# Half-major evacuation order for the RWKV chunk groups on the Activation and Vector engines, with matching semaphore counts

A Trainium2 kernel in raw Bass, reviewed for correctness before it was run.

## The reference

~~~python
import functools
import jax, jax.numpy as jnp
from jax import lax
import numpy as np
D_MODEL = 1024
BATCH = 1
SEQ = 1024
DEPTH = 1
DEC_BATCH = 8
DEC_SEQ = 1
PAST_LEN = 8192
PAGE_SIZE = 128
MIX_WIDTH = D_MODEL
HEAD_DIM = 64
RWKV_WIDTH = MIX_WIDTH // 2
RWKV_HEADS = RWKV_WIDTH // HEAD_DIM
RWKV_DECAY_LORA = 64
RWKV_A_LORA = 64
RWKV_GATE_LORA = 128
RWKV_GN_EPS = 64e-5
SWA_WIDTH = MIX_WIDTH - RWKV_WIDTH
SWA_HEADS = SWA_WIDTH // HEAD_DIM
SWA_KV_HEADS = 2
SWA_GROUP = SWA_HEADS // SWA_KV_HEADS
WINDOW = 128
ROPE_THETA = 10000.0
ATTN_SCALE = HEAD_DIM ** -0.5
D_FF = 2816
CONV_WIDTH = 3
NORM_EPS = 1e-6
MASK_VALUE = -1e30
RWKV_SIZES = (RWKV_WIDTH, RWKV_WIDTH, RWKV_WIDTH, RWKV_DECAY_LORA, RWKV_A_LORA, RWKV_GATE_LORA)
RWKV_COLS = sum(RWKV_SIZES)
SWA_SIZES = (SWA_WIDTH, SWA_KV_HEADS * HEAD_DIM, SWA_KV_HEADS * HEAD_DIM)
PROJ_COLS = RWKV_COLS + sum(SWA_SIZES)
kernel_name = 'hymba_rwkv7_swa_sink_convffn_step'
def _offsets(sizes):
    return [int(s) for s in np.cumsum(sizes)[:-1]]
def _rmsnorm(x, g):
    xf = x.astype(jnp.float32)
    y = xf * lax.rsqrt(jnp.mean(xf * xf, axis=-1, keepdims=True) + NORM_EPS)
    return (y * g.astype(jnp.float32)).astype(x.dtype)
def _rope(x, pos):
    half = HEAD_DIM // 2
    inv = ROPE_THETA ** (-jnp.arange(half, dtype=jnp.float32) / half)
    ang = pos.astype(jnp.float32)[:, None] * inv[None, :]
    cos = jnp.cos(ang)[None, :, None, :]
    sin = jnp.sin(ang)[None, :, None, :]
    x1 = x[..., :half].astype(jnp.float32)
    x2 = x[..., half:].astype(jnp.float32)
    return jnp.concatenate([x1 * cos - x2 * sin, x2 * cos + x1 * sin], axis=-1).astype(x.dtype)
def _wkv_scan(r, w, k, v, kk, a, S0):
    def step(S, inp):
        r_t, w_t, k_t, v_t, kk_t, a_t = inp
        sa = jnp.einsum('bhvk,bhk->bhv', S, -kk_t)
        S = (S * w_t[:, :, None, :] + sa[..., None] * (kk_t * a_t)[:, :, None, :]
             + v_t[..., None] * k_t[:, :, None, :])
        return S, jnp.einsum('bhvk,bhk->bhv', S, r_t)
    xs = tuple(jnp.swapaxes(t, 0, 1) for t in (r, w, k, v, kk, a))
    S_T, o = lax.scan(step, S0, xs)
    return S_T, jnp.swapaxes(o, 0, 1)
def _rwkv7(p, prev_row, S0, P):
    B, T, _ = p.shape
    f32 = jnp.float32
    prev = jnp.concatenate([prev_row[:, None, :].astype(p.dtype), p[:, :-1]], axis=1)
    xm = p + (prev - p) * P['rwkv_mu']
    r, k, v, wd, ad, gd = jnp.split(xm, _offsets(RWKV_SIZES), axis=-1)
    w_log = -jax.nn.softplus(-(P['rwkv_w0'] + jnp.tanh(wd) @ P['rwkv_w_up']).astype(f32)) - 0.5
    decay = jnp.exp(-jnp.exp(w_log))
    a = jax.nn.sigmoid((P['rwkv_a0'] + ad @ P['rwkv_a_up']).astype(f32))
    g = (jax.nn.sigmoid(gd) @ P['rwkv_g_up']).astype(f32)
    heads = lambda t: t.reshape(B, T, RWKV_HEADS, HEAD_DIM)
    kf = k.astype(f32)
    kk = heads(kf * P['rwkv_k_k'].astype(f32))
    kk = kk / jnp.maximum(jnp.sqrt(jnp.sum(kk * kk, axis=-1, keepdims=True)), 1e-12)
    kf = heads(kf * (1.0 + (a - 1.0) * P['rwkv_k_a'].astype(f32)))
    rf, vf, a, decay = heads(r.astype(f32)), heads(v.astype(f32)), heads(a), heads(decay)
    S_T, o = _wkv_scan(rf, decay, kf, vf, kk, a, S0.astype(f32))
    mu = jnp.mean(o, axis=-1, keepdims=True)
    var = jnp.mean(jnp.square(o - mu), axis=-1, keepdims=True)
    o = ((o - mu) * lax.rsqrt(var + RWKV_GN_EPS)).reshape(B, T, RWKV_WIDTH)
    o = o * P['rwkv_ln_w'].astype(f32) + P['rwkv_ln_b'].astype(f32)
    bonus = (jnp.sum(rf * kf * P['rwkv_r_k'].astype(f32), axis=-1, keepdims=True) * vf).reshape(B, T, RWKV_WIDTH)
    out = ((o + bonus) * g).astype(p.dtype)
    return out, S_T.astype(S0.dtype), p[:, -1]
def _sink_attention(q, k, v, qpos, kpos, sinks):
    s = jnp.einsum('...qkgd,...skd->...kgqs', q, k, preferred_element_type=jnp.float32) * ATTN_SCALE
    diff = qpos[..., :, None] - kpos[..., None, :]
    valid = (diff >= 0) & (diff < WINDOW) & (kpos[..., None, :] >= 0)
    s = jnp.where(valid[..., None, None, :, :], s, MASK_VALUE)
    sink = sinks.astype(jnp.float32).reshape(SWA_KV_HEADS, SWA_GROUP)[:, :, None, None]
    m = jnp.maximum(jnp.max(s, axis=-1, keepdims=True), sink)
    e = jnp.exp(s - m)
    prob = e / (jnp.sum(e, axis=-1, keepdims=True) + jnp.exp(sink - m))
    return jnp.einsum('...kgqs,...skd->...qkgd', prob.astype(v.dtype), v)
def _swa_prompt(q, k, v, sinks):
    B, T, _, _ = q.shape
    nb = T // WINDOW
    qb = q.reshape(B, nb, WINDOW, SWA_KV_HEADS, SWA_GROUP, HEAD_DIM)
    kb = k.reshape(B, nb, WINDOW, SWA_KV_HEADS, HEAD_DIM)
    vb = v.reshape(B, nb, WINDOW, SWA_KV_HEADS, HEAD_DIM)
    pad = ((0, 0), (1, 0), (0, 0), (0, 0), (0, 0))
    kc = jnp.concatenate([jnp.pad(kb[:, :-1], pad), kb], axis=2)
    vc = jnp.concatenate([jnp.pad(vb[:, :-1], pad), vb], axis=2)
    qpos = jnp.arange(T, dtype=jnp.int32).reshape(nb, WINDOW)
    kpos = qpos[:, :1] - WINDOW + jnp.arange(2 * WINDOW, dtype=jnp.int32)[None, :]
    o = _sink_attention(qb, kc, vc, qpos, kpos, sinks)
    keep = min(WINDOW, T)
    return o.reshape(B, T, SWA_WIDTH), k[:, -keep:], v[:, -keep:]
def _swa_sample(q, k, v, sinks, cache_k, cache_v):
    B, T, _, _ = q.shape
    L = cache_k.shape[1]
    kc = jnp.concatenate([cache_k.astype(k.dtype), k], axis=1)
    vc = jnp.concatenate([cache_v.astype(v.dtype), v], axis=1)
    kpos = PAST_LEN - L + jnp.arange(L + T, dtype=jnp.int32)
    qpos = PAST_LEN + jnp.arange(T, dtype=jnp.int32)
    o = _sink_attention(q.reshape(B, T, SWA_KV_HEADS, SWA_GROUP, HEAD_DIM), kc, vc, qpos, kpos, sinks)
    return o.reshape(B, T, SWA_WIDTH), kc[:, -L:], vc[:, -L:]
def _conv_ffn(h, conv_prev, P):
    T = h.shape[1]
    u = h @ P['ffn_w_up']
    ext = jnp.concatenate([conv_prev.astype(u.dtype), u], axis=1)
    z = P['ffn_conv_b']
    for j in range(CONV_WIDTH):
        z = z + ext[:, j:j + T] * P['ffn_conv_w'][j]
    za, zb = jnp.split(z, 2, axis=-1)
    return (jax.nn.silu(za) * zb) @ P['ffn_w_down'], ext[:, T:]
def _layer(x, c, pos, wkv0, shift0, conv0, attend, P):
    B, T, _ = x.shape
    mod = jax.nn.silu(c) @ P['w_ada'] + P['b_ada']
    sh1, sc1, g1, sh2, sc2, g2 = jnp.split(mod[:, None, :], 6, axis=-1)
    h = _rmsnorm(x, P['norm_pre_mix']) * (1.0 + sc1) + sh1
    proj = h @ P['w_in']
    p_rwkv, q, k, v = jnp.split(proj, _offsets((RWKV_COLS,) + SWA_SIZES), axis=-1)
    y_rwkv, wkv_T, shift_T = _rwkv7(p_rwkv, shift0, wkv0, P)
    q = _rope(q.reshape(B, T, SWA_HEADS, HEAD_DIM), pos)
    k = _rope(k.reshape(B, T, SWA_KV_HEADS, HEAD_DIM), pos)
    v = v.reshape(B, T, SWA_KV_HEADS, HEAD_DIM)
    y_swa, kbuf, vbuf = attend(q, k, v, P['swa_sinks'])
    mix = jnp.concatenate([y_rwkv, y_swa], axis=-1) @ P['w_out']
    x = x + g1 * _rmsnorm(mix, P['norm_post_mix'])
    h2 = _rmsnorm(x, P['norm_pre_ffn']) * (1.0 + sc2) + sh2
    ff, conv_T = _conv_ffn(h2, conv0, P)
    x = x + g2 * _rmsnorm(ff, P['norm_post_ffn'])
    return x, (wkv_T, shift_T, kbuf, vbuf, conv_T)
def setup_inputs(seed: int = 0) -> dict:
    key = jax.random.key(seed)
    ks = iter(jax.random.split(key, 48))
    L = DEPTH
    win = min(WINDOW, PAST_LEN)
    def nrm(shape, scale=1.0):
        return jax.random.normal(next(ks), shape, jnp.float32) * scale
    def unif(shape, lo, hi):
        return jax.random.uniform(next(ks), shape, jnp.float32, lo, hi)
    return {
        'x_prompt': nrm((BATCH, SEQ, D_MODEL)),
        'x_sample': nrm((DEC_BATCH, DEC_SEQ, D_MODEL)),
        'state_rwkv_wkv': nrm((L, DEC_BATCH, RWKV_HEADS, HEAD_DIM, HEAD_DIM), 0.3),
        'state_rwkv_shift': nrm((L, DEC_BATCH, RWKV_COLS)),
        'cache_swa_k': nrm((L, DEC_BATCH, win, SWA_KV_HEADS, HEAD_DIM)),
        'cache_swa_v': nrm((L, DEC_BATCH, win, SWA_KV_HEADS, HEAD_DIM)),
        'state_ffn_conv': nrm((L, DEC_BATCH, CONV_WIDTH - 1, 2 * D_FF)),
        'c_prompt': nrm((BATCH, D_MODEL)),
        'c_sample': nrm((DEC_BATCH, D_MODEL)),
        'w_ada': nrm((L, D_MODEL, 6 * D_MODEL), 0.5 * D_MODEL ** -0.5),
        'b_ada': nrm((L, 6 * D_MODEL), 0.01),
        'norm_pre_mix': 1.0 + nrm((L, D_MODEL), 0.05),
        'norm_post_mix': 1.0 + nrm((L, D_MODEL), 0.05),
        'norm_pre_ffn': 1.0 + nrm((L, D_MODEL), 0.05),
        'norm_post_ffn': 1.0 + nrm((L, D_MODEL), 0.05),
        'w_in': nrm((L, D_MODEL, PROJ_COLS), D_MODEL ** -0.5),
        'rwkv_mu': unif((L, RWKV_COLS), 0.0, 1.0),
        'rwkv_w0': unif((L, RWKV_WIDTH), -5.0, -1.0),
        'rwkv_w_up': nrm((L, RWKV_DECAY_LORA, RWKV_WIDTH), RWKV_DECAY_LORA ** -0.5),
        'rwkv_a0': nrm((L, RWKV_WIDTH), 0.1),
        'rwkv_a_up': nrm((L, RWKV_A_LORA, RWKV_WIDTH), RWKV_A_LORA ** -0.5),
        'rwkv_g_up': nrm((L, RWKV_GATE_LORA, RWKV_WIDTH), RWKV_GATE_LORA ** -0.5),
        'rwkv_k_k': 0.85 + nrm((L, RWKV_WIDTH), 0.05),
        'rwkv_k_a': 1.0 + nrm((L, RWKV_WIDTH), 0.05),
        'rwkv_r_k': nrm((L, RWKV_HEADS, HEAD_DIM), 0.1),
        'rwkv_ln_w': 1.0 + nrm((L, RWKV_WIDTH), 0.05),
        'rwkv_ln_b': nrm((L, RWKV_WIDTH), 0.01),
        'swa_sinks': nrm((L, SWA_HEADS), 0.5),
        'w_out': nrm((L, MIX_WIDTH, D_MODEL), MIX_WIDTH ** -0.5),
        'ffn_w_up': nrm((L, D_MODEL, 2 * D_FF), D_MODEL ** -0.5),
        'ffn_conv_w': nrm((L, CONV_WIDTH, 2 * D_FF), CONV_WIDTH ** -0.5),
        'ffn_conv_b': nrm((L, 2 * D_FF), 0.01),
        'ffn_w_down': nrm((L, D_FF, D_MODEL), D_FF ** -0.5),
    }
def reference(x_prompt, x_sample, state_rwkv_wkv, state_rwkv_shift, cache_swa_k, cache_swa_v,
              state_ffn_conv, c_prompt, c_sample, w_ada, b_ada, norm_pre_mix, norm_post_mix,
              norm_pre_ffn, norm_post_ffn, w_in, rwkv_mu, rwkv_w0, rwkv_w_up, rwkv_a0, rwkv_a_up,
              rwkv_g_up, rwkv_k_k, rwkv_k_a, rwkv_r_k, rwkv_ln_w, rwkv_ln_b, swa_sinks, w_out,
              ffn_w_up, ffn_conv_w, ffn_conv_b, ffn_w_down):
    B, T = x_prompt.shape[0], x_prompt.shape[1]
    Td = x_sample.shape[1]
    dt = x_prompt.dtype
    pos_p = jnp.arange(T, dtype=jnp.int32)
    pos_s = PAST_LEN + jnp.arange(Td, dtype=jnp.int32)
    yp, ys = x_prompt, x_sample
    new_p, new_s = [], []
    for l in range(DEPTH):
        P = dict(w_ada=w_ada[l], b_ada=b_ada[l], norm_pre_mix=norm_pre_mix[l],
                 norm_post_mix=norm_post_mix[l], norm_pre_ffn=norm_pre_ffn[l],
                 norm_post_ffn=norm_post_ffn[l], w_in=w_in[l], rwkv_mu=rwkv_mu[l],
                 rwkv_w0=rwkv_w0[l], rwkv_w_up=rwkv_w_up[l], rwkv_a0=rwkv_a0[l],
                 rwkv_a_up=rwkv_a_up[l], rwkv_g_up=rwkv_g_up[l], rwkv_k_k=rwkv_k_k[l],
                 rwkv_k_a=rwkv_k_a[l], rwkv_r_k=rwkv_r_k[l], rwkv_ln_w=rwkv_ln_w[l],
                 rwkv_ln_b=rwkv_ln_b[l], swa_sinks=swa_sinks[l], w_out=w_out[l],
                 ffn_w_up=ffn_w_up[l], ffn_conv_w=ffn_conv_w[l], ffn_conv_b=ffn_conv_b[l],
                 ffn_w_down=ffn_w_down[l])
        yp, st_p = _layer(yp, c_prompt, pos_p,
                          jnp.zeros((B, RWKV_HEADS, HEAD_DIM, HEAD_DIM), dt),
                          jnp.zeros((B, RWKV_COLS), dt),
                          jnp.zeros((B, CONV_WIDTH - 1, 2 * D_FF), dt),
                          _swa_prompt, P)
        ys, st_s = _layer(ys, c_sample, pos_s, state_rwkv_wkv[l], state_rwkv_shift[l],
                          state_ffn_conv[l],
                          functools.partial(_swa_sample, cache_k=cache_swa_k[l], cache_v=cache_swa_v[l]),
                          P)
        new_p.append(st_p)
        new_s.append(st_s)
    wkv_p, shift_p, k_p, v_p, conv_p = [jnp.stack(a) for a in zip(*new_p)]
    wkv_s, shift_s, k_s, v_s, conv_s = [jnp.stack(a) for a in zip(*new_s)]
    return (yp, ys, wkv_p, shift_p, k_p, v_p, conv_p, wkv_s, shift_s, k_s, v_s, conv_s)
_drawn_inputs = setup_inputs
def setup_inputs(seed=0):
    import zlib
    import numpy as np
    out = dict(_drawn_inputs(seed))
    spreads = {}
    factors = {'norm_post_mix': 3.951,
     'norm_post_ffn': 3.874,
     'rwkv_ln_w': 4.051,
     'rwkv_ln_b': 27.116,
     'swa_sinks': 8.0,
     'ffn_conv_b': 8.0}
    for name, (base, spread) in spreads.items():
        noise = np.random.default_rng([zlib.crc32(name.encode()), seed]).standard_normal(out[name].shape)
        drawn = base * np.exp(spread * noise) if base else spread * noise
        out[name] = __import__('jax').numpy.asarray(drawn.astype(out[name].dtype))
    for name, factor in factors.items():
        out[name] = (out[name] * factor).astype(out[name].dtype)
    return out
~~~

## The kernel before

This version passed the check below.

Parts that the change does not touch are left out, as marked.

~~~python
from contextlib import ExitStack
import numpy as np
import concourse.bass as bass
from concourse import mybir
F32 = mybir.dt.float32
F32R = mybir.dt.float32r
U32 = mybir.dt.uint32
ALU = mybir.AluOpType
ACT = mybir.ActivationFunctionType
AX = mybir.AxisListType
P = 128
D = 1024
KD = D // P
T = 1024
NS = 8
N = T + NS
SL = N // 3
HD = 64
RW = 512
NJ = RW // P
RC = 14
PC = 20
FF = 2816
FC = FF // P
CW = 3
C = 64
NCH = T // C
NT = T // P
PW = N + 2
PO = 2
KAPPA = float(np.exp(np.float32(-0.5)))
NORM_EPS = 1e-6
GN_EPS = 64e-5
MASKED = -1e30
NORM_FLOOR = 1e-24
SCALE = HD ** -0.5
LEVELS = (2, 4, 8, 16, 32)
CONSTS = [("ident", P), ("swap", P), ("headsum", P), ("ones", P), ("cumsum", 2 * P),
          ("after", C), ("upto", C), ("eye", C), ("window", 2 * P)]
PARAMS = [("b_ada", 48), ("norm_pre_mix", 8), ("norm_post_mix", 8), ("norm_pre_ffn", 8),
# ... lines 41 to 49 left out
CONST_AT, CONST_N = columns(CONSTS)
PARAM_AT, PARAM_N = columns(PARAMS)
def build_program(nc, io):
    ctx = ExitStack()
    with ctx:
        base = (nc.sbuf_base + 63) // 64 * 64
        end = nc.sbuf_base + nc.sbuf_bytes_remaining
        def sb(name, shape, dt, off):
            size = int(np.prod(shape[1:])) * 4
            assert base + off + size <= end, (name, off, size, end - base)
            return nc.alloc_sbuf_tensor_at(name, shape, dt, offset=base + off)
        def place(names, at):
            out = []
            for name, shape, dt in names:
                out.append(sb(name, shape, dt, at))
                at += (int(np.prod(shape[1:])) * 4 + 31) // 32 * 32
            return out, at
        def sem(name):
            return ctx.enter_context(nc.semaphore(name))
        (cst, lvl, par, mod, cT, cTs, shift_st, tail_shift, conv_add, lora, g_up, gs1, gs2, gate, Pc, eps,
         sc_mod), at = place([
            ("cst", [P, CONST_N], F32), ("lvl", [P, 2 * (len(LEVELS) + 1), C], U32), ("par", [P, PARAM_N], F32),
            ("mod", [P, 48, 9], F32), ("cT", [P, KD, 9], F32), ("cTs", [P, KD, 9], F32),
            ("shift_st", [P, RC, NS], F32), ("tail_shift", [P, RC, NS + 1], F32),
# ... lines 74 to 94 left out
        NU = 18
        (UNI, AB, BB, KB, WO, SMP), FB = place([
            ("UNI", [P, NU, NCH, C], F32), ("AB", [P, NCH, P], F32), ("BB", [P, NCH, P], F32), ("KB", [P, NCH, P], F32),
            ("WO", [P, NJ, C], F32), ("SMP", [P, NJ, 6, NS], F32)], REM)
        (Alpha, R, Aff, Beta, Tm, aTm, W1, bTm, NbT, Yc, kTm, TT, NkT, vTm, _, _, Ein, St) = (
            UNI[:, n] for n in range(NU))
        ALPHA_R_AFF, BETA_T, A_W1, B_NBT = UNI[:, 0:3], UNI[:, 3:5], UNI[:, 5:7], UNI[:, 7:9]
        TB = UNI[:, 14:16].rearrange("p n u c -> p (n u c)").rearrange("p (u s) -> p u s", s=P)
# ... lines 103 to 123 left out
        x1_dram = nc.dram_tensor("x1_dram", [P, KD, N], F32).ap()
        scr_a = nc.dram_tensor("scr_a", [6, NS, RW], F32).ap()
        scr_o = nc.dram_tensor("scr_o", [NS, 8, 2, 32], F32).ap()
# ... lines 127 to 131 left out
        ps = ctx.enter_context(nc.psum_tensor("ps", [P, 8, 512], F32))
        def const(name):
            a, b = CONST_AT[name]
            return cst[:, a:b]
        def param(name, n):
            return par[:, PARAM_AT[name][0] + n:PARAM_AT[name][0] + n + 1]
        def params(name):
            return par[:, PARAM_AT[name][0]:PARAM_AT[name][1]]
        def slices(ap):
            return ap.rearrange("p (s t) -> p s t", s=3)
        def three(bank_set):
            return ps[:, 3 * bank_set:3 * bank_set + 3, 0:SL]
        def col(first, n):
            return par[:, bass.ds(n + first, 1)]
        def at_chunk(t, n):
            return t[:, bass.ds(n, 1), :].rearrange("p o c -> p (o c)")
        def one(ap, index):
            return ap[bass.ds(index, 1)].rearrange("o p n -> (o p) n")
        sqA = [PT[:, 0, 0:N], PT[:, 1, 0:N]]
        sqA_sum = PT[:, 2, 0:N]
        ones, ident, bones = const("ones"), const("ident"), const("headsum")
        dve_step, act_step = sem("dve_step"), sem("act_step")
        consts_in, small_out = sem("consts_in"), sem("small_out")
        x_in = [sem(f"x_in{i}") for i in range(4)]
        raw_in = [sem(f"raw_in{i}") for i in range(4)]
        zeros_set, silu_c, ada_used, mod_ready = sem("zeros_set"), sem("silu_c"), sem("ada_used"), sem("mod_ready")
        sq_ready, sumsq_ready, std_ready = sem("sq_ready"), sem("sumsq_ready"), sem("std_ready")
        sq_used = sem("sq_used")
        h_ready, h_hi, h_lo = sem("h_ready"), sem("h_hi"), sem("h_lo")
        w_hi, w_lo = sem("w_hi"), sem("w_lo")
        proj_ready, proj_out = sem("proj_ready"), sem("proj_out")
        S = {}
        LAST_LEVEL = len(LEVELS) - 1
        GROUPS = [("M", "aT"), ("MT", "NbT", "bT"), ("MkT", "NkT", "kT")]
        for n in range(len(LEVELS)):
            GROUPS += [(f"Y{n}",), (f"Z{n}",) if n < LAST_LEVEL else ("W1",), (f"ZT{n}",)]
        GROUPS += [("G", "H"), ("A", "RG"), ("E",), ("O",)]
        FIRST_BANK = {0: (0, 2), 1: (4, 0), 2: (4, 0), len(GROUPS) - 4: (0, 2), len(GROUPS) - 3: (0, 2),
                      len(GROUPS) - 2: (0, 1), len(GROUPS) - 1: (2, 3)}
        for n in range(3, len(GROUPS) - 4):
            FIRST_BANK[n] = (2 * n - 2) % 4, (2 * n - 1) % 4
        STEPS = [x for group in GROUPS for x in group]
        GROUP_OF = {x: n for n, group in enumerate(GROUPS) for x in group}
        ON_ACT = {"aT", "bT", "kT", "W1", "H", "E", "O"} | {f"Y{n}" for n in range(len(LEVELS))}
        dve_steps = [x for x in STEPS if x not in ON_ACT]
        act_steps = [x for x in STEPS if x in ON_ACT]
        def evacuated(name, pair, half):
            order = act_steps if name in ON_ACT else dve_steps
            return s("unit_act" if name in ON_ACT else "unit_dve"), (pair * len(order) + order.index(name)) * 2 + half + 1
        def computed(name, pair, half):
            return s("unit_mm"), (pair * len(GROUPS) + GROUP_OF[name]) * 2 + half + 1
        def y_copies(pair, level, half):
            return (pair * len(LEVELS) + level) * 2 + half + 1
        def t_copies(pair, level, half):
            return (pair * (len(LEVELS) + 1) + level) * 2 + half + 1
        WIDTH = {1: 1, 2: 2, 3: 4}
        def banks_of(group, half):
            first = FIRST_BANK[group][half]
            return range(first, first + WIDTH[len(GROUPS[group])])
        def results(name, half):
            n, x = GROUP_OF[name], GROUPS[GROUP_OF[name]].index(name)
            b = banks_of(n, half)
            all_of = ps[:, b[0]:b[-1] + 1, :].rearrange("p b (c s) -> p (b c) s", s=len(b) * C)
            return all_of[:, :, x * C:(x + 1) * C]
        def before_in(bank, group, half):
            for back in range(1, 2 * len(GROUPS) + 1):
                g = group * 2 + half - back
                n, h = g // 2 % len(GROUPS), g % 2
                if bank in banks_of(n, h):
                    return n, h, g < 0
            return None
        EARLY = {"ZT0": ["decay"], "ZT1": ["rate"], "ZT2": ["log"], "ZT3": ["norm"], "ZT4": ["kk", "bonus"]}
        SAMPLE_STEPS = 5
        LATE = {0: "cum", 2: "alpha", 4: "beta", 6: "kappa", 8: "values"}
        def overlapped(chain, prep):
            order = []
            if not chain:
                first = [piece for pieces in EARLY.values() for piece in pieces]
                for n, piece in enumerate(first):
                    order.append((piece, None))
                    if n < SAMPLE_STEPS:
                        order.append(("sample", n))
            for c in range(NCH):
                if prep and c in LATE:
                    order.append((LATE[c], None))
                if chain:
                    order.append(("chain", c))
            if prep:
                order.append(("ends", None))
            return order
        def s(name):
            if name not in S:
                S[name] = sem(name)
            return S[name]
        JOBS = 2 * FC + KD * (FC // 2)
        block = ctx.enter_context(nc.Block())
        ADA_A, ADA_B = 16, 32
        @block.sync
        def _(sp):
# ... lines 231 to 296 left out
            def tile(src, slot, count):
                if count is not None:
                    sp.wait_ge(s("w3_lo"), count)
                dma(raw3[:, slot], src, s(f"raw3_in{slot}"))
# ... lines 301 to 326 left out
        XG = [PT[:, 12, PO:PW], PT[:, 18, PO:PW], dif[:, 0], dif[:, 1]]
        POOL_FROM = 5
        @block.tensor
        def _(pe):
# ... lines 331 to 337 left out
            def ada_turn(g, bank, at):
# ... lines 339 to 342 left out
                mm.then_inc(s("ada_turned"), 1)
            def product(bank_set, w, x, x_ready=None, order=range(KD)):
                for k in order:
                    if x_ready is not None:
                        pe.wait_ge(*x_ready(k))
                    for n, (a, b) in enumerate(((0, 0), (0, 1), (1, 0))):
                        for t in range(3):
                            mm = nc.tensor.matmul(ps[:, 3 * bank_set + t, 0:SL], w[:, a, k * P:(k + 1) * P],
                                                  x[:, k, b, t * SL:(t + 1) * SL],
                                                  start=(k == order[0] and n == 0), stop=(k == order[-1] and n == 2))
                return mm
            pe.wait_ge(silu_c, 1)
# ... lines 355 to 409 left out
            def turn_probs(u):
# ... lines 411 to 414 left out
                for j in range(4):
                    for kt in range(2):
                        if i == 0 and kt == 0:
                            continue
                        mm = nc.tensor.transpose(ps[:, 4 + j // 2, ((j % 2) * 2 + kt) * P:((j % 2) * 2 + kt + 1) * P],
# ... lines 420 to 439 left out
            for u in range(2 * NT):
                if u + 2 < 2 * NT:
                    scores(u + 2)
                g = (ADA_A + 2 * u) // 4
                if u % 2 == 0 and u >= 2:
                    ada_turn(g - 1, 7, 0)
                turn_probs(u)
                if u % 2 == 0 and u >= 2:
                    pe.wait_ge(s("mod_added"), g - ADA_A // 4)
                for n in (2 * u, 2 * u + 1):
# ... lines 450 to 452 left out
            def sample_attention(n):
# ... lines 454 to 459 left out
                elif n == 1:
                    pe.wait_ge(s("sk_turned"), 1)
                    for b in range(NS):
                        for kv in range(2):
                            h = slice(HD * kv, HD * kv + HD)
                            mm = nc.tensor.matmul(ps[:, 2 + kv, b * 4:b * 4 + 4], KTs[h, b, :],
                                                  PT[h, 14:18, PO + T + b], start=True, stop=True)
# ... lines 467 to 534 left out
            def chunks(j):
                def tiles_of(half):
                    for c in range(8 * half, 8 * half + 8):
                        for hh in range(2):
                            yield slice(HD * hh, HD * hh + HD), c
                def free_banks(group, half):
                    for bank in banks_of(group, half):
                        n, h, earlier = before_in(bank, group, half)
# ... lines 543 to 585 left out
                for n in range(len(LEVELS)):
                    before = "MT" if n == 0 else f"ZT{n - 1}"
                    for half in range(2):
                        pe.wait_ge(*evacuated("MT", j, half))
                        pe.wait_ge(*evacuated("M" if n == 0 else f"Z{n - 1}", j, half))
                        both(f"Y{n}", half, BB, Tm)
# ... lines 592 to 600 left out
                    for half in range(2):
                        pe.wait_ge(*evacuated(f"Y{n}", j, half))
                        pe.wait_ge(s("y_second"), y_copies(j, n, half))
                        pe.wait_ge(*evacuated(before, j, half))
                        both(f"ZT{n}", half, AB, TT)
# ... lines 606 to 608 left out
                for half in range(2):
                    pe.wait_ge(*evacuated(f"ZT{LAST_LEVEL}", j, half))
                    pe.wait_ge(s("t_first"), t_copies(j, LAST_LEVEL + 1, half))
                    pe.wait_ge(*evacuated("W1", j, half))
# ... lines 613 to 706 left out
            def total_of_squares(bank_set, most, added, last, count):
                pe.wait_ge(s("sq_added"), added)
                for src, start in ((most, True), (last, False)):
                    if not start:
                        pe.wait_ge(s("sq_c"), count)
                    for t in range(3):
                        mm = nc.tensor.matmul(ps[:, 3 * bank_set + t, 0:SL], ones, src[:, t * SL:(t + 1) * SL],
                                              start=start, stop=not start)
                mm.then_inc(s("sq_total"), 1)
            pe.wait_ge(s("out_out"), KD)
# ... lines 717 to 729 left out
            def down(i, w3):
                pe.wait_ge(s("w3_lo"), w3)
                pe.wait_ge(s("g_lo"), i * 2)
                for k in range(KD):
# ... lines 734 to 741 left out
                    for f in range(2):
                        w = spl3[:, (first + f) % 3]
                        for n, (a, b) in enumerate(((0, 0), (0, 1), (1, 0))):
                            for t in range(3):
                                mm = nc.tensor.matmul(ps[:, 3 * (down_set(i, y)) + t, 0:SL], w[:, a, k * P:(k + 1) * P],
                                                      act2[:, f, b, t * SL:(t + 1) * SL],
                                                      start=(f == 0 and n == 0), stop=(f == 1 and n == 2))
                    mm.then_inc(s("ffn_mm"), 1)
            LAST = FC // 2
            def is_last(i):
                return isinstance(i, int) and i == LAST
            def up2(i):
                return i * 4 if is_last(i) else i * 4 + 1
# ... lines 755 to 774 left out
        def _(act):
# ... lines 776 to 837 left out
            for kv in range(2):
                h = slice(HD * kv, HD * kv + HD)
                nc.scalar.activation(Kz[h, kv, :], PT[h, 18, PO:PO + T], ACT.Copy).then_inc(s("k_padded"), 1)
            def exps(u):
# ... lines 842 to 848 left out
            def move(u):
                i, kv = u // 2, u % 2
                act.wait_ge(s("probs_turns"), u + 1)
                kt = slice(1, 2) if i == 0 else slice(0, 2)
                nc.scalar.activation(PR[:, u % 2, :, kt, :],
                                     ps[:, 4:6, :].rearrange("p b (j k c) -> p (b j) k c", k=2, c=P)[:, :, kt, :],
# ... lines 855 to 859 left out
            for u in range(2 * NT):
                exps(u)
                if u >= 1:
                    move(u - 1)
                if u >= 2 and u % 2 == 0:
                    ada_out(ADA_A // 4 + u // 2 - 1, 7)
            move(2 * NT - 1)
# ... lines 867 to 890 left out
            def prepare(piece, j):
# ... lines 892 to 916 left out
                elif piece == "cum":
                    for m in range(4):
                        act.wait_ge(s("p_cum"), 4 * j + m + 1)
                        cum = ps[:, 4 + m % 3, :].rearrange("p (i x t) -> p i x t", x=2, t=P)
                        q = slice(2 * m * P, (2 * m + 2) * P)
                        for f, x, sign in ((F5, 0, -1), (F6, 0, 1), (Alpha.rearrange("p u c -> p (u c)"), 1, -1)):
                            ins = nc.scalar.activation(f[:, q].rearrange("p (i t) -> p i t", t=P), cum[:, :, x, :],
                                                       ACT.Exp, scale=sign * KAPPA)
                        ins.then_inc(s("decays"), 1)
                elif piece == "ends":
                    act.wait_ge(s("alpha"), j + 1)
                    if j == 0:
                        act.wait_ge(s("bd_zero"), 4)
                    for h in (slice(0, HD), slice(HD, P)):
                        ins = nc.scalar.activation(AB[h, :, h], Alpha[h], ACT.Copy)
                    ins.then_inc(s("alpha_bd"), 1)
                    act.wait_ge(s("p_values"), j + 1)
                    if j >= 1:
                        act.wait_ge(*computed("O", j - 1, 1))
                    nc.scalar.activation(vTm, ps[:, 4:6, :].rearrange("p b (i c) -> p (b i) c", c=C),
                                         ACT.Copy).then_inc(s("v_tokens"), 1)
            def evacuate(name, j, half):
                u = slice(8 * half, 8 * half + 8)
                src = results(name, half)
                act.wait_ge(*computed(name, j, half))
                for other in GROUPS[GROUP_OF[name]]:
                    if other not in ON_ACT:
                        act.wait_ge(*evacuated(other, j, half))
                if name[0] == "Y":
                    nc.scalar.activation(Yc[:, u], src, ACT.Copy).then_inc(s("y_compact"), 1)
                    nc.scalar.activation(AB[0:HD, u, 0:HD], src[0:HD], ACT.Copy).then_inc(s("unit_act"), 1)
                    return
                if name == "aT" and half == 0:
                    act.wait_ge(s("ends_ready"), j + 1)
                if name == "O":
                    dst = PT[:, 8 + j, PO:PO + T].rearrange("p (u c) -> p u c", c=C)
                else:
                    dst = {"aT": aTm, "bT": bTm, "kT": kTm, "W1": W1, "H": hm(j), "E": Ein}[name]
                nc.scalar.activation(dst[:, u], src, ACT.Copy).then_inc(s("unit_act"), 1)
            def first_head(j, level, half):
                u = slice(8 * half, 8 * half + 8)
                act.wait_ge(*evacuated("MT" if level == 0 else f"ZT{level - 1}", j, half))
                nc.scalar.activation(TB[0:HD, u, 0:HD], TT[0:HD, u], ACT.Copy).then_inc(s("t_first"), 1)
            for j in range(NJ + 1):
                for piece, c in overlapped(j >= 1, j < NJ):
                    if piece == "sample":
                        sample_attention(c)
                    elif piece != "chain":
                        prepare(piece, j)
                    elif c % 8 == 7:
                        evacuate("O", j - 1, c // 8)
                if j == NJ - 1:
                    act.wait_ge(s("smp_turns"), 1)
                    act.wait_ge(s("bonus"), NJ)
                    nc.scalar.activation(SM48, ps[0:48, 6, :], ACT.Copy).then_inc(s("sm48_ready"), 1)
                if j < NJ:
                    for name in [x for x in STEPS[:-1] if x in ON_ACT or x == "MT" or x[:2] == "ZT"]:
                        for half in range(2):
                            if name in ON_ACT:
                                evacuate(name, j, half)
                            else:
                                first_head(j, 0 if name == "MT" else int(name[2:]) + 1, half)
                        if j + 1 < NJ:
                            for piece in EARLY.get(name, []):
                                prepare(piece, j + 1)
            act.wait_ge(s("or_turns"), 1)
            nc.scalar.activation(PT[:, 8:12, PO + T:PW], ps[:, 5, 0:4 * NS].rearrange("p (j b) -> p j b", b=NS),
                                 ACT.Copy).then_inc(s("o_sample"), 1)
            def gn_square(j):
                act.wait_ge(s("centred"), j + 1)
                nc.scalar.activation(XG[j], PT[:, j, PO:PW], ACT.Square).then_inc(s("gn_square"), 1)
            def gn_log(j):
                act.wait_ge(s("gn_var"), j + 1)
                nc.scalar.activation(slices(XG[j]), ps[:, 0:3, 0:SL], ACT.Ln, bias=eps[:, 1:2], scale=1.0 / HD
                                     ).then_inc(s("gn_log"), 1)
            def gn_std(j):
                act.wait_ge(s("gn_log"), j + 1)
                nc.scalar.activation(XG[j], XG[j], ACT.Exp, scale=-0.5).then_inc(s("gn_std"), 1)
            def mix_hi(k, row, signal):
                nc.scalar.activation(XS[:, k, 0], PT[:, row, PO:PW], ACT.Copy).then_inc(s(signal), 1)
            def whi_out(n):
                act.wait_ge(raw_in[n % 4], ((ADA_A + ADA_B + PC + n) // 4 + 1) * 16)
                whi(n % 2, n % 4)
            gn_square(0)
            act.wait_ge(s("wkvs_out"), 16)
            gn_square(1)
            gn_log(0)
            act.wait_ge(s("states_out"), 16)
            mix_hi(4, 14, "mix_hi_a")
            gn_square(2)
            gn_log(1)
            gn_std(0)
            gn_std(1)
            gn_square(3)
            mix_hi(5, 15, "mix_hi_a")
            gn_log(2)
            mix_hi(6, 16, "mix_hi_a")
            gn_log(3)
            gn_std(2)
            gn_std(3)
            mix_hi(7, 17, "mix_hi_a")
            whi_out(0)
            for j in range(NJ):
                act.wait_ge(s("gated"), j + 1)
                mix_hi(j, j, "mix_hi_r")
# ... lines 1022 to 1037 left out
            def w3(m_slot, in_count, used):
                act.wait_ge(s(f"raw3_in{m_slot}"), in_count * 16)
                if used is not None:
                    act.wait_ge(s("ffn_mm"), used)
                nc.scalar.activation(spl3[:, m_slot, 0], raw3[:, m_slot], ACT.Copy).then_inc(s("w3_hi"), 1)
# ... lines 1043 to 1049 left out
            def evac_up(c, chunk, job, bank_set, before):
# ... lines 1051 to 1055 left out
                nc.scalar.activation(slices(Z[:, c]), three(bank_set), ACT.Identity, bias=col(b, chunk),
                                     scale=col(a, chunk)).then_inc(s("up_out"), 1)
            def gate_up(pair, slot):
                act.wait_ge(s("conv_done"), pair * 2 + 1)
                nc.scalar.activation(Z[:, 0], Z[:, 0], ACT.Silu).then_inc(s("silu_done"), 1)
                act.wait_ge(s("g_done"), pair + 2)
                nc.scalar.activation(act2[:, slot, 0], G[:], ACT.Copy).then_inc(s("g_hi"), 1)
            act.wait_ge(s("ffn_mm"), 1)
# ... lines 1064 to 1073 left out
            def act_body(i, last):
# ... lines 1075 to 1082 left out
                w3(2, i * 2 + 2, i * 12 + 3)
                if not last:
                    w3(0, i * 2 + 3, i * 12 + 4)
                evac_up(1, i * 2 + (FC + 1), i * 12 + 4, 1, i * 2 + 2)
# ... lines 1087 to 1098 left out
        def _(pool):
# ... lines 1100 to 1121 left out
            pool.wait_ge(s("s_mixed"), 1)
            for b in (AB[:], BB[:], KB[:], TB):
                nc.gpsimd.memset(b, 0.0).then_inc(s("bd_zero"), 1)
            eye = const("eye").unsqueeze(1).broadcast_to([P, NCH, C])
# ... lines 1126 to 1160 left out
        def _(dve):
# ... lines 1162 to 1259 left out
            for u in range(2 * NT):
                normalise(u)
                if u + 2 < 2 * NT:
                    mask_max(u + 2)
                if u >= 2 and u % 2 == 0:
                    modulation(ADA_A + 2 * u - 4, 4, 7).then_inc(s("mod_added"), 1)
            modulation(ADA_A + ADA_B - 4, 4, 7).then_inc(s("mod_added"), 1)
# ... lines 1267 to 1283 left out
            def prepare(piece, j):
                r, k, v = (PT[:, c + j, PO:PW] for c in (0, 4, 8))
                q = slice(0, T)
                if piece == "rate":
                    dve.wait_ge(s("sig_rate"), j + 1)
# ... lines 1289 to 1312 left out
                elif piece == "beta":
                    if j == 0:
                        dve.wait_ge(s("bd_zero"), 4)
                    link(nc.vector.tensor_tensor(Beta, unit(F1), unit(F6), ALU.mult))
                    for h in (slice(0, HD), slice(HD, P)):
                        ins = nc.vector.tensor_copy(BB[h, :, h], Beta[h])
                    ins.then_inc(s("beta_bd"), 1)
                elif piece == "kappa":
                    for h in (slice(0, HD), slice(HD, P)):
                        ins = nc.vector.tensor_tensor(KB[h, :, h], unit(F4)[h], unit(F6)[h], ALU.mult)
                elif piece == "ends":
# ... lines 1324 to 1332 left out
            def below(dst, u, out):
                for h in (slice(0, HD), slice(HD, P)):
                    ins = nc.vector.tensor_tensor(dst[h, u, h], out[h],
                                                  const("after")[h].unsqueeze(1).broadcast_to([HD, 8, C]), ALU.mult)
                return ins
            def evacuate(name, j, half):
                u = slice(8 * half, 8 * half + 8)
                out = results(name, half)
                dve.wait_ge(*computed(name, j, half))
                if name == "MT":
                    below(BB, u, out)
                    link(nc.vector.copy_predicated(TT[:, u], all8(lvl[:, 1]), out))
# ... lines 1345 to 1351 left out
                elif name in ("NbT", "NkT"):
                    ins = nc.vector.tensor_tensor((NbT if name == "NbT" else NkT)[:, u], out, all8(const("upto")), ALU.mult)
                elif name[0:2] == "ZT":
                    n = int(name[2:]) + 1
                    ins = nc.vector.copy_predicated(TT[:, u], all8(lvl[:, 2 * n + 1]), out)
                    link(ins)
                    ins = nc.vector.tensor_copy(TB[HD:P, u, HD:P], TT[HD:P, u])
                elif name[0] == "Z":
                    n = int(name[1:]) + 1
                    ins = nc.vector.copy_predicated(Tm[:, u], all8(lvl[:, 2 * n]), out)
                elif name == "G":
                    for h in (slice(0, HD), slice(HD, P)):
                        ins = nc.vector.tensor_copy(BB[h, u, h], out[h])
                else:
                    dst = (Aff if name == "A" else R)[:, u]
                    ins = nc.vector.tensor_tensor(dst, dst, out, ALU.add)
                ins.then_inc(s("unit_dve"), 1)
            def chain(j, c):
                if c == 0:
                    dve.wait_ge(*evacuated("E", j, 1))
                    nc.vector.tensor_copy(St[:, 1], Ein[:, 0]).then_inc(s("state_ready"), 1)
                    return
                dve.wait_ge(s("state_mm"), j * (NCH - 1) + c)
                dst = St[:, c + 1] if c + 1 < NCH else WO[:, j]
                nc.vector.tensor_tensor(dst, ps[:, 7, 0:C], Ein[:, c], ALU.add).then_inc(s("state_ready"), 1)
            def over_v(i):
                return V6[:, i, :].unsqueeze(1).broadcast_to([P, 32, HD])
            def over_k(x):
                return x[:].unsqueeze(2).broadcast_to([P, 32, HD])
            def sample(n):
                if n == 0:
                    dve.wait_ge(s("wkv_in"), 16 * 5)
                    link(nc.vector.tensor_tensor(sTmp, sWKV, over_v(0), ALU.mult))
                elif n == 1:
                    link(nc.vector.tensor_reduce(sa[:], sTmp, AX.X, ALU.add))
                elif n == 2:
                    link(nc.vector.tensor_tensor(sWKV, sWKV, over_v(1), ALU.mult))
                elif n == 3:
                    link(nc.vector.tensor_tensor(sTmp, over_k(sa), over_v(3), ALU.mult))
                elif n == 4:
                    link(nc.vector.tensor_tensor(sWKV, sWKV, sTmp, ALU.subtract))
                elif n == 5:
                    link(nc.vector.tensor_tensor(sTmp, over_k(V32), over_v(2), ALU.mult))
                elif n == 6:
                    link(nc.vector.tensor_tensor(sWKV, sWKV, sTmp, ALU.add))
                elif n == 7:
                    link(nc.vector.tensor_tensor(sTmp, sWKV, over_v(4), ALU.mult))
                elif n == 8:
                    nc.vector.tensor_reduce(Osm[:], sTmp, AX.X, ALU.add).then_inc(s("sample_o"), 1)
            SAMPLE_AT = ["Y1", "Z1", "Y2", "Z2", "Y3", "Z3", "Y4", "W1"]
            for j in range(NJ + 1):
                for piece, c in overlapped(j >= 1, j < NJ):
                    if piece == "sample":
                        sample_attention(c)
                    elif piece != "chain":
                        prepare(piece, j)
                    else:
                        chain(j - 1, c)
                        if j == NJ and c == 0:
                            sample(8)
                if j < NJ:
                    for name in STEPS:
                        for half in range(2):
                            if name[0] == "Y":
                                u = slice(8 * half, 8 * half + 8)
                                dve.wait_ge(s("y_compact"), y_copies(j, int(name[1:]), half))
                                nc.vector.tensor_copy(AB[HD:P, u, HD:P], Yc[HD:P, u]).then_inc(s("y_second"), 1)
                            elif name in dve_steps:
                                evacuate(name, j, half)
                        if j + 1 < NJ:
                            for piece in EARLY.get(name, []):
                                prepare(piece, j + 1)
                        elif name in SAMPLE_AT:
                            sample(SAMPLE_AT.index(name))
            def centre(j):
                dve.wait_ge(s("gn_mean"), j + 1)
                nc.vector.scalar_tensor_tensor(slices(PT[:, j, PO:PW]), three(min(j, 1)), -1.0 / HD,
                                               slices(PT[:, 8 + j, PO:PW]), ALU.mult, ALU.add).then_inc(s("centred"), 1)
            def normalised(j):
                Y = PT[:, j, PO:PW]
                dve.wait_ge(s("gn_std"), j + 1)
                link(nc.vector.tensor_tensor(Y, Y, XG[j], ALU.mult))
                link(nc.vector.tensor_scalar(Y, Y, param("rwkv_ln_w", j), param("rwkv_ln_b", j), ALU.mult, ALU.add))
                link(nc.vector.tensor_tensor(Y, Y, PT[:, 4 + j, PO:PW], ALU.add))
            def gated(j, bank_set):
                Y = PT[:, j, PO:PW]
                dve.wait_ge(s("gn_gate"), j + 1)
                nc.vector.tensor_tensor(slices(Y), three(bank_set), slices(Y), ALU.mult).then_inc(s("gated"), 1)
            def mix_low(j):
                dve.wait_ge(s("mix_hi_r"), j + 1)
                nc.vector.tensor_tensor(XS[:, j, 1], PT[:, j, PO:PW], XS[:, j, 0].bitcast(F32), ALU.subtract
                                        ).then_inc(s("mix_lo_r"), 1)
            def low_out(n):
                dve.wait_ge(w_hi, PC + n + 1)
                w_low(n % 2, n % 4).then_inc(w_lo, 1)
            centre(0)
            centre(1)
            centre(2)
            normalised(0)
            centre(3)
            gated(0, 1)
            normalised(1)
            gated(1, 1)
            normalised(2)
            gated(2, 0)
            mix_low(0)
            normalised(3)
            low_out(0)
            gated(3, 1)
            for j in range(1, NJ):
                mix_low(j)
# ... lines 1463 to 1519 left out
            def conv(c, chunk, count):
# ... lines 1521 to 1528 left out
                nc.vector.tensor_tensor(z[:, T:N], z[:, T:N], at_chunk(conv_add, chunk), ALU.add
                                        ).then_inc(s("conv_done"), 1)
            def form(pair, slot):
                dve.wait_ge(s("silu_done"), pair + 1)
                dve.wait_ge(s("conv_done"), pair * 2 + 2)
                nc.vector.tensor_tensor(G[:], Z[:, 0], Z[:, 1], ALU.mult).then_inc(s("g_done"), 1)
                dve.wait_ge(s("g_hi"), pair + 1)
                nc.vector.tensor_tensor(act2[:, slot, 1], G[:], act2[:, slot, 0].bitcast(F32), ALU.subtract
                                        ).then_inc(s("g_lo"), 1)
                dve.wait_ge(s("g_lo"), pair + 1)
            low3(0, 4)
            conv(0, 0, 1)
# ... lines 1541 to 1556 left out
            def dve_body(i, last):
# ... lines 1558 to 1568 left out
                low3(2, i * 6 + 6)
                if not last:
                    low3(0, i * 6 + 7)
                conv(1, i * 2 + (FC + 1), i * 4 + 4)
# ... lines 1573 to 1634 left out
def host_arrays(v):
# ... lines 1636 to 1641 left out
    a["ada"] = np.ascontiguousarray(v["w_ada"][0].reshape(4, 2, P, 12, 512).transpose(3, 0, 2, 1, 4)).reshape(48, P, D)
    pair = np.concatenate([np.r_[j * HD:(j + 1) * HD, (4 + j) * HD:(5 + j) * HD] for j in range(4)])
    q0 = RC * P
    cols = np.concatenate([np.arange(q0), q0 + pair, np.arange(q0 + RW, PC * P)])
    a["w_in"] = _tiles(v["w_in"][0][:, cols])
    rows = np.concatenate([np.arange(RW), RW + pair])
    a["w_out"] = _tiles(v["w_out"][0][rows])
    a["up"] = _tiles(v["ffn_w_up"][0])
# ... lines 1650 to 1653 left out
    for name, width in PARAMS:
        if name == "sinks":
            p = np.broadcast_to(v["swa_sinks"][0][None, :], (P, 8))
        elif name == "sink_rows":
            p = np.tile(v["swa_sinks"][0], 16)[:, None]
# ... lines 1659 to 1675 left out
OUTPUTS = [("o_y", [P, KD, N]), ("o_shift", [P, RC, NS + 1]), ("o_ks", [NS, P, P]), ("o_vs", [NS, P, P]),
# ... lines 1677 to 1690 left out
def kernel(**inputs):
# ... lines 1692 to 1695 left out
    io = {n: nc.dram_tensor(n, a.shape, mybir.dt.from_np(a.dtype), kind="ExternalInput").ap()
          for n, a in arrays.items()}
    for n, shape in OUTPUTS:
        io[n] = nc.dram_tensor(n, shape, F32, kind="ExternalOutput").ap()
# ... lines 1700 to 1703 left out
~~~

## The change

The Tensor engine computes each group of chunk products half by half, but the Vector engine drained both halves of one result before it started the next result of the same group. The change drains every result of a half before going on to the next half, so the banks of half 0 come free sooner and the next group can start. A single list `halves` now gives the order to both engines. `evacuated` takes its wait counts from that same list, so every waiter follows the new order.

~~~diff
--- before.py
+++ after.py
@@ -172,13 +172,14 @@
             FIRST_BANK[n] = (2 * n - 2) % 4, (2 * n - 1) % 4
         STEPS = [x for group in GROUPS for x in group]
         GROUP_OF = {x: n for n, group in enumerate(GROUPS) for x in group}
         ON_ACT = {"aT", "bT", "kT", "W1", "H", "E", "O"} | {f"Y{n}" for n in range(len(LEVELS))}
-        dve_steps = [x for x in STEPS if x not in ON_ACT]
-        act_steps = [x for x in STEPS if x in ON_ACT]
+        halves = [(x, half) for group in GROUPS for half in range(2) for x in group]
+        dve_steps = [(x, half) for x, half in halves if x not in ON_ACT]
+        act_steps = [(x, half) for x, half in halves if x in ON_ACT]
         def evacuated(name, pair, half):
             order = act_steps if name in ON_ACT else dve_steps
-            return s("unit_act" if name in ON_ACT else "unit_dve"), (pair * len(order) + order.index(name)) * 2 + half + 1
+            return s("unit_act" if name in ON_ACT else "unit_dve"), pair * len(order) + order.index((name, half)) + 1
         def computed(name, pair, half):
             return s("unit_mm"), (pair * len(GROUPS) + GROUP_OF[name]) * 2 + half + 1
         def y_copies(pair, level, half):
             return (pair * len(LEVELS) + level) * 2 + half + 1
@@ -969,15 +970,16 @@
                     act.wait_ge(s("smp_turns"), 1)
                     act.wait_ge(s("bonus"), NJ)
                     nc.scalar.activation(SM48, ps[0:48, 6, :], ACT.Copy).then_inc(s("sm48_ready"), 1)
                 if j < NJ:
-                    for name in [x for x in STEPS[:-1] if x in ON_ACT or x == "MT" or x[:2] == "ZT"]:
-                        for half in range(2):
-                            if name in ON_ACT:
-                                evacuate(name, j, half)
-                            else:
-                                first_head(j, 0 if name == "MT" else int(name[2:]) + 1, half)
-                        if j + 1 < NJ:
+                    for name, half in halves:
+                        if name == "O":
+                            continue
+                        if name in ON_ACT:
+                            evacuate(name, j, half)
+                        elif name == "MT" or name[:2] == "ZT":
+                            first_head(j, 0 if name == "MT" else int(name[2:]) + 1, half)
+                        if j + 1 < NJ and half == 1:
                             for piece in EARLY.get(name, []):
                                 prepare(piece, j + 1)
             act.wait_ge(s("or_turns"), 1)
             nc.scalar.activation(PT[:, 8:12, PO + T:PW], ps[:, 5, 0:4 * NS].rearrange("p (j b) -> p j b", b=NS),
@@ -1409,16 +1411,17 @@
                         chain(j - 1, c)
                         if j == NJ and c == 0:
                             sample(8)
                 if j < NJ:
-                    for name in STEPS:
-                        for half in range(2):
-                            if name[0] == "Y":
-                                u = slice(8 * half, 8 * half + 8)
-                                dve.wait_ge(s("y_compact"), y_copies(j, int(name[1:]), half))
-                                nc.vector.tensor_copy(AB[HD:P, u, HD:P], Yc[HD:P, u]).then_inc(s("y_second"), 1)
-                            elif name in dve_steps:
-                                evacuate(name, j, half)
+                    for name, half in halves:
+                        if name[0] == "Y":
+                            u = slice(8 * half, 8 * half + 8)
+                            dve.wait_ge(s("y_compact"), y_copies(j, int(name[1:]), half))
+                            nc.vector.tensor_copy(AB[HD:P, u, HD:P], Yc[HD:P, u]).then_inc(s("y_second"), 1)
+                        elif name not in ON_ACT:
+                            evacuate(name, j, half)
+                        if half == 0:
+                            continue
                         if j + 1 < NJ:
                             for piece in EARLY.get(name, []):
                                 prepare(piece, j + 1)
                         elif name in SAMPLE_AT:
~~~

## The check

The check is the build for the chip, then a run in the instruction-level simulator with its race detector on. The run must end, and the outputs must be finite and agree with the reference within bounds. The ways it can end:

A. it passes
B. a data race: two accesses to the same memory (SBUF, PSUM or DRAM) that nothing orders, a PSUM bank conflict among them
C. a semaphore race: a wait that different increments can meet, or an increment or clear that is not ordered with a wait and can change what the wait sees
D. deadlock or hang: instructions wait on each other for ever, whether the build finds the cycle, the simulator stops, or the run times out
E. NaN or inf turns up in an output or on the way
F. wrong values: finite, but they differ from the reference by more than the check allows
G. a read of memory that was never written or still holds another tile's data, or an access out of bounds
H. the build refuses the kernel: no space, an operand or instruction that the hardware rules do not allow, or a check of the builder such as low-precision accumulation
I. the chip stops the program with an error

## The review, before the run

**Counts of `unit_dve`.** Seventeen names are drained by DVE: M, MT, NbT, MkT, NkT, Z0 to Z3, ZT0 to ZT4, G, A and RG. `dve_steps` therefore has 34 entries per pair, as many as the old `len * 2`.
- The new order is M0, M1, MT0, NbT0, MT1, NbT1, MkT0, NkT0, MkT1, NkT1, then the levels, G0, G1, A0, RG0, A1, RG1.
- NbT0 moves from count 5 to 4, and MT1 from 4 to 5.
- The DVE loop walks `halves` and calls `evacuate` under `elif name not in ON_ACT`. Each call increments once, so program order equals list order.

**Counts of `unit_act`.** Twelve names give 24 entries. Every group has at most one ACT member, so ACT's order and every numeric wait are unchanged. O is skipped in the loop and drained at `c % 8 == 7` of the next trip. That falls after E1 and before the next pair's aT0, where the list puts it.

**Other counters.** `y_compact`, `y_second` and `t_first` still advance level by level with half 0 first. The Y and ZT groups have a single member, and MT0 still precedes MT1.

**Implied orders that became weaker.** Among the Vector engine's drains only three changed: NbT0 no longer implies MT1, NkT0 no longer implies MkT1, and RG0 no longer implies A1.
- A waiter on half h of the later name still gets half h of the earlier name.
- `tiles_of(half)` yields only chunks `8 * half` to `8 * half + 7`, so the half 0 products that use it do not read half 1 storage.
- E0 can now start on bank 0 while DVE drains A1 from banks 2 and 3.
- O0 on bank 2 has A and RG half 1 as its predecessor in `before_in`.

**Early overwrites.** NbT0, NkT0 and RG0 each write only `u` of their own half, after `computed(name, j, half)`. Earlier readers of those slices come before that product in Tensor engine order. MT0 overwrites BB only in its own units.

**PSUM banks.** The Trainium skill's PSUM page says two engines on the same bank and quadrant collide even when both only read.
- Group 1 uses banks 4–7 for half 0 and 0–3 for half 1. MT, NbT and bT are interleaved within them.
- ACT's bT0 still waits for MT0 and NbT0 through `act.wait_ge(*evacuated(other, j, half))`. DVE is then on banks 0–3, or waiting for group 2 half 0, whose banks wait for bT0.
- Groups 2, G/H and A/RG follow the same pattern. The last has no ACT member.

**Deadlock.** ACT now runs first head MT0, bT0, first head MT1, bT1. bT0 needs group 1 half 0 plus MT0 and NbT0, which DVE drains consecutively. MT1 needs group 1 half 1, whose banks 0–3 need only M and aT. Waits that became stronger, such as MT1 implying NbT0, depend only on products the Tensor engine has already issued. No cycle appears.

**Hooks.** `EARLY` and `SAMPLE_AT` contain only single-member groups (ZT, Y, Z and W1). The guards `half == 1` and `if half == 0: continue` run each piece once, at its old place.

**Same-engine hazards.** The linked `copy_predicated` on TT stays inside one `evacuate` call, so nothing new comes between it and what follows. RG0 reads and writes R in place and shares nothing with A1.

**Numerics.** The operations, operands and dtypes are unchanged. Neither uninitialised memory nor shapes are involved.

**Least trust.** The elided Tensor engine and Pool code deserves the least trust. A hand-computed `unit_dve` count, or a remaining use of `dve_steps` as a list of names, would be off there. Every visible wait goes through `evacuated`. A half 0 wait on NbT, NkT or RG that stood for both halves would now be too weak, but the visible waits match halves.

A 0.89, B 0.04, C 0.01, D 0.03, E 0.003, F 0.015, G 0.004, H 0.007, I 0.001

Forecast: A.

## The result

The version passed the check.

## Which parts matter

Each of these was run through the same check:

- the change without its part at lines 973 to 979 (from `for name in [x for x in STEPS[:-1] if x in ON_ACT or x == "MT" or x[:2`) of the kernel before: passed the check
- the change without its part at lines 1413 to 1420 (from `for name in STEPS:`) of the kernel before: deadlocked ("DeadlockException: Deadlock detected! / simulate(): machine quiescent with 10 timeline(s) still parked — deadlock: /   core 0 I-1718: parked on SemWait { wait: SyncWait { sync_type: semaphore, id: 206, ant_name: Some("unit_dve"), wait_mode: sem_ge_imm, wait_value: Some(1), wait_reg: None }, receive_overhead_ns: 12 }")

## Why

The change alters the order in which VectorE drains PSUM. It holds because the drain loop and the wait counts both come from one list, `halves`. The full version passed, which agrees with that.

**Counts.** VectorE drains 17 names, which gives 34 increments of `unit_dve` per pair, before and after.
- For pair 0 the new counts are M0 1, M1 2, MT0 3, NbT0 4, MT1 5, NbT1 6, MkT0 7, NkT0 8, MkT1 9, NkT1 10. At the end come A0 31, RG0 32, A1 33, RG1 34.
- The formula `pair * len(order) + order.index((name, half)) + 1` gives those numbers.
- The loop `for name, half in halves` with `elif name not in ON_ACT: evacuate(name, j, half)` makes the increments in that order.
- A slip would be new counts with a correctly guarded name-major loop (not run). The fourth increment would then come from MT1. A waiter for NbT0 at 4 would go ahead before NbT0 was drained.

**The run that deadlocked.** With the VectorE loop put back, the test is again `elif name in dve_steps:` with `name` a string. After the change `dve_steps` holds pairs `(x, half)`, so the test is false for every name. No `evacuate` is emitted on VectorE, and `unit_dve` never rises.
- The message fits: the parked wait is on `unit_dve` with value 1, which is `evacuated("M", 0, 0)`.
- In code order, ScalarE's first drain, aT half 0, waits for `computed` and then for M half 0, its partner in the group. Tensor engine code also waits on M half 0, so the message does not tell which engine I-1718 belongs to.
- No holder stands behind this wait. The increment is missing from the program.
- This run therefore shows that the list and the loop must change together. It does not test a mismatch of order.

**The ScalarE part.** Leaving it out passed. No group has more than one ScalarE name, so `act_steps` counts as before with either loop.
- The old loop only puts the first-head copy of MT1 ahead of bT0.
- MT1 needs group 1 half 1 on banks 0–3. Those were last used by M and aT, not by bT0, so no cycle closes.
- The ScalarE rewrite is not needed for correctness in this check.

**Banks within a half.** Group 1 half 0 uses banks 4–7 and half 1 uses banks 0–3. MT, NbT and bT lie side by side in each bank.
- ScalarE's bT0 is kept off VectorE's reads by `act.wait_ge(*evacuated(other, j, half))`, which covers MT0 and NbT0.
- In the old order those waits also covered MT1. Now VectorE may drain MT1 while bT0 is copied, but in the other four banks.
- Without that wait for both partners, the engines could read the same bank together (not run).

**Orders that became weaker.** NbT0 no longer implies MT1, NkT0 no longer implies MkT1, and RG0 no longer implies A1. The visible waits name the half they need, and `tiles_of(half)` takes only that half's chunks. E half 0 uses bank 0, while A1 lies in banks 2–3.

**Hooks.** The names in `EARLY` and `SAMPLE_AT` all stand in groups of one. The guards on `half` therefore run each piece once, after both halves, as before.

**Not settled.** Much of the Tensor engine code is left out above. That its waits suffice under the new order rests on the pass alone, and no run measures whether banks really come free sooner.

## On a chip

The pass holds for the simulator's timing. By the Trainium skill's page "PSUM — Partial Sum Buffer", two engines on one bank and quadrant at the same time raise an error and can return wrong data, so on a chip the new overlap of MT1 with bT0 rests on their lying in different banks, and the waits for MT0 and NbT0 keep bT0 apart from VectorE's reads of its own banks. No chip run is shown, and neither is any gain in speed.

## The review in hindsight

The review was right. The deciding step was "program order equals list order", backed by the recount of NbT0 and MT1 and by the list of the three implied orders among the Vector engine's drains that became weaker. It then checked that half 0 readers touch only half 0 storage and banks.

Its closing doubt, "a remaining use of `dve_steps` as a list of names", describes the mechanism of the run that deadlocked, though the review looked for it in the elided code: a string tested against a list of pairs is never found, and every VectorE drain disappears. The full change has no such use in the lines shown, because the loop now tests `name not in ON_ACT`.

The review's finding that the order and the counts of `unit_act` are unchanged agrees with the run that left the ScalarE part out and passed. The part of the Tensor engine code that is left out could only be given a probability.

## What to carry to other kernels

When wait counts are computed from an order list, check that the loop making the increments walks the same list, and recount a few entries by hand. When the elements of a list change type, look at every membership test on it: a test that is now always false can drop instructions silently, and here it showed up as a wait on the first count, which never came. When a drain order is interleaved more finely, list which waits used to imply another drain and check that no reader, and no later writer of the same storage or bank, leaned on that.
